# A change to a kernel

A Trainium2 kernel in raw Bass. Each change is traced through the code before it is run; then its result is given, and at the end why.

## The inputs

From the reference program:

~~~python
D_MODEL = 1024
BATCH = 1
SEQ = 512
DEPTH = 1
SSM_WIDTH = 512
SSM_GROUP = 16
SSM_GROUPS = SSM_WIDTH // SSM_GROUP
SSM_STATE = 64
DT_MIN = 0.001
DT_MAX = 0.1
N_HEADS = 8
N_KV_HEADS = 2
HEAD_DIM = 64
Q_PER_KV = N_HEADS // N_KV_HEADS
ATTN_WIDTH = N_HEADS * HEAD_DIM
KV_WIDTH = N_KV_HEADS * HEAD_DIM
WINDOW = 128
BLOCK = 128
SPLITS = (SSM_WIDTH,
          SSM_WIDTH + ATTN_WIDTH,
          SSM_WIDTH + ATTN_WIDTH + KV_WIDTH,
          SSM_WIDTH + ATTN_WIDTH + 2 * KV_WIDTH,
          SSM_WIDTH + ATTN_WIDTH + 2 * KV_WIDTH + D_MODEL)
IN_COLS = SSM_WIDTH + ATTN_WIDTH + 2 * KV_WIDTH + 2 * D_MODEL
N_GROUPS = 4
EXPERTS_PER_GROUP = 4
N_EXPERTS = N_GROUPS * EXPERTS_PER_GROUP
TOP_K = 2
D_EXPERT = 256
EPS = 1e-6
NEG = -1e30
kernel_name = "hybrid_s5_swa_sink_hmoe"
~~~

The reference program's inputs, by name, type and shape:

~~~text
x: float32 [1, 512, 1024]
norm_mix: float32 [1, 1024]
w_in: float32 [1, 1024, 3328]
ssm_lam_re: float32 [1, 32, 64]
ssm_lam_im: float32 [1, 32, 64]
ssm_log_dt: float32 [1, 32]
ssm_b_re: float32 [1, 32, 64, 16]
ssm_b_im: float32 [1, 32, 64, 16]
ssm_c_re: float32 [1, 32, 16, 64]
ssm_c_im: float32 [1, 32, 16, 64]
ssm_d: float32 [1, 512]
w_ssm_glu_val: float32 [1, 512, 1024]
w_ssm_glu_gate: float32 [1, 512, 1024]
q_norm: float32 [1, 64]
k_norm: float32 [1, 64]
attn_sinks: float32 [1, 8]
w_attn_up: float32 [1, 512, 1024]
w_out: float32 [1, 1024, 1024]
norm_ffn: float32 [1, 1024]
w_coarse: float32 [1, 1024, 4]
w_fine: float32 [1, 1024, 16]
w_expert_up: float32 [1, 16, 1024, 512]
w_expert_down: float32 [1, 16, 256, 1024]
~~~

## The kernel

This version passes the check below. Parts that the changes do not touch are left out, as marked.

~~~python
import math
from contextlib import ExitStack
import concourse.bass as bass
from concourse import mybir
F32 = mybir.dt.float32
F32R = mybir.dt.float32r
I32 = mybir.dt.int32
U32 = mybir.dt.uint32
ALU = mybir.AluOpType
ACT = mybir.ActivationFunctionType
AX_X = mybir.AxisListType.X
P = 128
# ... lines 13 to 19 left out
def hybrid_layer(nc, x, norm_mix, w_in, lam_re, lam_im, log_dt, b_re, b_im, c_re, c_im, d_skip,
                 w_glu_val, w_glu_gate, q_norm, k_norm, sinks, w_attn_up, w_out, norm_ffn,
                 w_coarse, w_fine, w_up, w_down, out):
    SEQ, D = x.shape[1], x.shape[2]
    DC = D // P
    TT = SEQ // P
    SSM_W = d_skip.shape[1]
    CT_ = SSM_W // P
    GROUPS, STATE = lam_re.shape[1], lam_re.shape[2]
    GCH = b_re.shape[3]
    ST = GROUPS * STATE // P
    SPC = ST // CT_
    SUB = 4
    CH = SEQ // SUB
    TCH = 2 * GCH
    HEADS, HD = sinks.shape[1], q_norm.shape[1]
    KVH = 2
    QPK = HEADS // KVH
    AW = HEADS * HD
    KW = KVH * HD
    NG = w_coarse.shape[2]
    NE = w_fine.shape[2]
    EPG = NE // NG
    DE = w_down.shape[2]
    UP_N = 2 * DE
    CAP = P
    MORE = SEQ // CAP - 1
    EARLY = 2
# ... lines 48 to 52 left out
    with ExitStack() as ctx:
        def sb(name, shape, dt=F32):
            return ctx.enter_context(nc.sbuf_tensor(name, shape, dt))
        def sem(name):
            return ctx.enter_context(nc.semaphore(name))
        SLOT = DC * 512
        DOWN = 2 * D
        SSM_FLOATS = 2 * 512 + 2 * 512 + 2 * SPC * (SUB + 1) * TCH + 512 + 2 * 512 + 2 * 512 + 2 * 512 + 6 * 512
        PIECE = DC * 256
        sizes = dict(raw=2 * PIECE, pair=4 * PIECE, ht=2 * SLOT, uz=CT_ * 512, qy=4 * 512, gs=SLOT, ga=SLOT, u4=ST * CH,
                     att=3 * 1024, v=TT * KW, kt=KVH * SEQ, ssm=max(SSM_FLOATS, 4 * DOWN))
# ... lines 64 to 66 left out
        arenas = [sb("arena_front", [P, n_front]), sb("arena_back", [P, sum(sizes.values()) - n_front])]
# ... lines 68 to 71 left out
        def part(name, start, size, /, **dims):
            o = at[name] + start
            v = arenas[0][:, o:o + size] if name in front else arenas[1][:, o - n_front:o - n_front + size]
            if dims:
                v = v.rearrange("row (%s) -> row %s" % (" ".join(dims), " ".join(dims)),
                                **{k: d for k, d in list(dims.items())[1:]})
            return v
# ... lines 79 to 95 stand in the diff
        uT = part("uz", 0, CT_ * 512, c=CT_, j=SUB, n=CH)
        zT = part("uz", 0, CT_ * 512, c=CT_, t=SEQ)
        qT = part("qy", 0, 4 * 512, h=4, t=SEQ)
        u4 = part("u4", 0, ST * CH, s=ST, n=CH)
# ... lines 100 to 106 left out
        def R(i):
            return part("att", i * P, P)[0:ST, :]
# ... lines 109 to 121 left out
        Ec, Es = spart("Ec", q=SPC, n=CH), spart("Es", q=SPC, n=CH)
        w1T = spart("w1T", f=2, q=SPC, n=P)
# ... lines 124 to 137 stand in the diff
        ones = sb("ones", [P, P])
        slot_no = sb("slot_no", [P, CAP])
        neg_dist = sb("neg_dist", [P, 2 * P])
        tok_id = sb("tok_id", [P, TT])
        e_no = sb("e_no", [P, NE])
        e_rev = sb("e_rev", [P, NE])
        par_i = sb("par_i", [P, 1], I32)
# ... lines 145 to 152 stand in the diff
        ssq = sb("ssq", [P, 2 * TT])
        rstd = sb("rstd", [P, 2 * TT])
# ... lines 155 to 157 left out
        prm = sb("prm", [P, 7, ST])
        b_raw = spart("Sre", 0, 512, f=2, s=ST, h=GCH)
        c_raw = spart("Sim", 0, 512, f=2, c=CT_, p=STATE)
        c_exp = part("ga", 0, 1024, f=2, c=CT_, g=2, p=STATE)
# ... lines 162 to 167 left out
        rw = sb("rw", [P, DC, NG + NE])
# ... lines 169 to 175 stand in the diff
        flag = sb("flag", [1, 1], I32)
        idx_all = sb("idx_all", [P, NE], U32)
        gate_all = sb("gate_all", [P, NE])
        idx = sb("idx", [P, 2], U32)
        gate = sb("gate", [P, 1])
# ... lines 181 to 183 left out
        pj = [bank("pj0"), bank("pj1")]
        tp = [bank("tp0"), bank("tp1")]
# ... lines 186 to 198 stand in the diff
        sq_done = sem("sq_done")
        var_done = sem("var_done")
        rstd_done = sem("rstd_done")
        xn_done = sem("xn_done")
        hT_done = sem("hT_done")
        pj_full, tp_full = sem("pj_full"), sem("tp_full")
        pj_free = [sem("pj_free0"), sem("pj_free1")]
        tp_free = [sem("tp_free0"), sem("tp_free1")]
# ... lines 207 to 212 left out
        prm_act, prm_dve = sem("prm_act"), sem("prm_dve")
        rows_done, prm_done, cexp_done, ct_done, bbd_done = (sem(n) for n in ("rows_done", "prm_done", "cexp_done", "ct_done", "bbd_done"))
# ... lines 215 to 219 left out
        z_sq, z_arg, z_th, z_done = (sem(n) for n in ("z_sq", "z_arg", "z_th", "z_done"))
        mg_full, mg_act, mg_free, merged_done = (sem(n) for n in ("mg_full", "mg_act", "mg_free", "merged_done"))
        x2_done = sem("x2_done")
        n2_done, h2T_done, lg_full = (sem(n) for n in ("n2_done", "h2T_done", "lg_full"))
# ... lines 224 to 227 left out
        pick_done, idx_full, idx_done = (sem(n) for n in ("pick_done", "idx_full", "idx_done"))
        gathered = [sem("gathered0"), sem("gathered1")]
        y_stored = [sem("y_stored0"), sem("y_stored1")]
        xt_full, xt_done, up_full, th_done, act_done = (sem(n) for n in ("xt_full", "xt_done", "up_full", "th_done", "act_done"))
        at_full, at_done, dn_full, y_scaled = (sem(n) for n in ("at_full", "at_done", "dn_full", "y_scaled"))
        o_pick, o_idxf, o_idx, o_gath, o_xt, o_xtd, o_up = (sem(n) for n in ("o_pick", "o_idxf", "o_idx", "o_gath", "o_xt", "o_xtd", "o_up"))
# ... lines 234 to 238 left out
        pj_order, tp_order = [], []
# ... lines 240 to 250 stand in the diff
        for i in range(2 * DC + 1):
# ... lines 252 to 261 left out
        n_pj, n_tp = len(pj_order), len(tp_order)
        def uses(order, key):
            n = order.index(key)
            return n, n % 2, n // 2
        KV0 = SSM_W + AW
        G0 = KV0 + 2 * KW
        pieces = [("in", 0), ("in", 256), ("in", KV0), ("in", SSM_W), ("in", SSM_W + 256)] + \
                 [("in", G0 + 256 * i) for i in range(DC)] + [("merge", P * m) for m in range(DC)] + \
# ... lines 270 to 277 stand in the diff
            if n < P_QKV:
                eng.wait_ge(pj_full, pj_order.index(("u", 2 * n + 1)) + 1)
            elif n < P_G:
                eng.wait_ge(pj_full, pj_order.index(("qkv", TT * (n - P_QKV + 1) - 1)) + 1)
            elif n < P_M:
                eng.wait_ge(pj_full, pj_order.index(("gate", 2 * (n - P_G) + 1)) + 1)
# ... lines 284 to 290 stand in the diff
            else:
                eng.wait_ge(low_done_v, on_dve.index(n) + 1)
        def piece_loads(n):
# ... lines 294 to 312 stand in the diff
            return part("att", (m % 2) * 1536, 1536, f=3, t=SEQ)
        def bc(v, shape):
            return v.broadcast_to(shape)
# ... lines 316 to 318 left out
        def _(sp):
            for t in range(TT):
                sp.dma_start(x_in[:, t, :], x[0, t * P:(t + 1) * P, :]).then_inc(x_loaded[t], 16)
            def load_piece(n):
                kind, c0 = pieces[n]
# ... lines 324 to 336 left out
            for f, m in enumerate((b_re, b_im)):
                v = m[0].rearrange("(s g) p h -> g p s h", g=2)
                for gl in range(2):
# ... lines 340 to 346 stand in the diff
                sp.dma_start(qg[h * HD:(h + 1) * HD, 1:2], k_norm[0].rearrange("(p o) -> p o", o=1)).then_inc(small_loaded, 16)
            sp.dma_start(sink[:], sinks[0:1, :].broadcast_to([P, HEADS])).then_inc(small_loaded, 16)
            sp.dma_start(rw[:, :, 0:NG], w_coarse[0].rearrange("(k p) n -> p k n", p=P)).then_inc(small_loaded, 16)
            sp.dma_start(rw[:, :, NG:NG + NE], w_fine[0].rearrange("(k p) n -> p k n", p=P)).then_inc(small_loaded, 16)
            load_piece(2)
            load_piece(3)
            sp.wait_ge(uT_done, CT_)
            for j in range(SUB):
                for q in range(SPC):
                    sp.dma_start(u4[j * TCH:(j + 1) * TCH, q::SPC, :],
                                 uT[q * TCH:(q + 1) * TCH, :, j, :]).then_inc(u4_loaded, 16)
# ... lines 358 to 378 stand in the diff
                    sp.dma_start(ring[r].rearrange("p (k n) -> p k n", k=DC),
# ... lines 380 to 402 left out
        def _(g):
            n_pool = [0]
            def link(ins):
                n_pool[0] += 1
                ins.then_inc(pool_chain, 1)
                g.wait_ge(pool_chain, n_pool[0])
# ... lines 409 to 411 left out
            g.affine_select(out=ident[:], in_=ident[:], compare_op=ALU.not_equal, fill=1.0, base=0,
                            pattern=[[-1, P]], channel_multiplier=1).then_inc(const_ready, 1)
            g.iota(par_i[:], pattern=[[0, 1]], base=0, channel_multiplier=1).then_inc(const_ready, 1)
            g.wait_ge(const_ready, 1)
            def inverse_root(dst, src, width, ready, n, done):
                g.wait_ge(ready, n)
# ... lines 418 to 423 stand in the diff
            g.iota(slot_no[:], pattern=[[1, CAP]], base=0, channel_multiplier=0,
                   allow_small_or_imprecise_dtypes=True).then_inc(const_ready, 1)
            g.iota(tok_id[:], pattern=[[P, TT]], base=0, channel_multiplier=1,
                   allow_small_or_imprecise_dtypes=True).then_inc(const_ready, 1)
# ... lines 428 to 520 left out
        def _(act):
# ... lines 522 to 547 stand in the diff
                act.activation(uT[:, c].rearrange("p j n -> p n j"), pj[b][:].rearrange("p (n j) -> p n j", j=SUB),
                               ACT.Copy).then_inc(pj_free[b], 1)
                act.wait_ge(pj_free[b], uses(pj_order, ("u", c))[2] + 1)
                act.sem_inc(uT_done, 1)
                if c == 2:
                    split_high(2)
            for j in range(3 * TT):
                n, b, _ = uses(pj_order, ("qkv", j))
# ... lines 556 to 644 left out
            for m in range(DC):
# ... lines 646 to 649 left out
                act.activation(merge_tmp(m)[:, 0, :], merge_banks(m)[0][:], ACT.Tanh, scale=0.25).then_inc(mg_act, 1)
                if m:
                    merged_high(m - 1)
            merged_high(DC - 1)
# ... lines 654 to 660 stand in the diff
                    act.dma_start(h2_rows[(t - 1) * P:t * P, :], xg[(t - 1) % 2]).then_inc(h2_stored[t - 1], 16)
            act.wait_ge(n2_done, TT)
            act.dma_start(h2_rows[(TT - 1) * P:, :], xg[(TT - 1) % 2]).then_inc(h2_stored[TT - 1], 16)
# ... lines 664 to 696 left out
            with act.If(over > 0):
                for b in range(2):
                    act.wait_ge(y_stored[b], 8 * NE)
                with act.Fori(0, MORE) as j:
                    with act.Fori(0, NE) as e:
# ... lines 702 to 706 left out
                        for h in range(2):
                            act.activation(y_out[0][:, h * 512:(h + 1) * 512], mb[h][:], ACT.Copy,
                                           scale=gate[:, 0:1]).then_inc(o_y, 1)
# ... lines 710 to 713 left out
        def _(v):
            n_dve = [0]
            def mark(ins):
                n_dve[0] += 1
                ins.then_inc(dve_chain, 1)
            def settle():
                v.wait_ge(dve_chain, n_dve[0])
            def link(ins):
                mark(ins)
                settle()
# ... lines 724 to 748 stand in the diff
            v.wait_ge(prm_act, 1)
            dt_bc = bc(ldt[:, 1, :].rearrange("s (g o) -> s g o", o=1), [ST, 2, STATE])
            g2 = lambda i: R(i).rearrange("s (g p) -> s g p", g=2)
            tt(g2(2), g2(0), dt_bc, ALU.mult).then_inc(prm_dve, 1)
# ... lines 753 to 755 left out
            link(stt(R(4), R(10), -TWO_PI_HIGH, R(3), ALU.mult, ALU.add))
            link(stt(R(4), R(10), -TWO_PI_LOW, R(4), ALU.mult, ALU.add))
# ... lines 758 to 797 stand in the diff
            settle()
            link(ts(R(17), R(13), 1.0, None, ALU.subtract))
# ... lines 800 to 805 left out
            mark(tt(R(20), R(20), R(21), ALU.subtract))
            settle()
# ... lines 808 to 815 stand in the diff
            for f in range(2):
# ... lines 817 to 820 left out
            n, b, used = uses(tp_order, ("prm",))
# ... lines 822 to 966 left out
            def scan_tile(c):
# ... lines 968 to 971 left out
                X, Y = (mb[i][:].rearrange("p (q n) -> p q n", q=SPC) for i in range(2))
# ... lines 973 to 1054 left out
            for m in range(DC):
# ... lines 1056 to 1063 left out
                v.sem_inc(mg_free, 1)
                link(stt(t3[:, 1, :], ts_gate[:, m, :], 1.0, t3[:, 1, :], ALU.add, ALU.mult))
                stt(t3[:, 1, :], t3[:, 1, :], 0.25, t3[:, 2, :], ALU.mult, ALU.add).then_inc(merged_done, 1)
                if m:
# ... lines 1068 to 1088 stand in the diff
            s_ = lambda i: rs_[:, i, :]
            col = lambda i: s_(i).rearrange("p (t o) -> p t o", o=1)
# ... lines 1091 to 1122 left out
            link(tt(s_(9), s_(8), s_(4), ALU.mult))
            link(tt(s_(10), s_(9), s_(6), ALU.mult))
# ... lines 1125 to 1132 stand in the diff
            link(ts(r(7), r(6), -float(4 * SEQ), float(4 * SEQ), ALU.mult, ALU.add))
            tt(pos[:].rearrange("p e t -> p t e"), r(10), r(7), ALU.add).then_inc(route_done, 1)
            v.wait_ge(route_done, 1)
            for e in range(NE):
                if e >= 2:
                    v.wait_ge(idx_full, e - 1)
                tt(pick[e % 2], bc(slot_no[:].rearrange("p (o n) -> p o n", o=1), [P, TT, CAP]),
                   bc(pos[:, e, :].rearrange("p (t o) -> p t o", o=1), [P, TT, CAP]), ALU.is_equal).then_inc(pick_done, 1)
                if e in (EARLY + 1, NE - 1):
# ... lines 1142 to 1150 stand in the diff
                link(tt(r(9), r(oh), r(10), ALU.mult))
                link(v.tensor_reduce(s_(12), r(9), AX_X, ALU.add))
# ... lines 1153 to 1156 left out
                link(v.tensor_copy(dest[:, k, :], s_(11)))
# ... lines 1158 to 1175 stand in the diff
                    rows_turned(1 - r_, i * 2 + (r_ + 2))
            swiglu(0, NE - 1)
# ... lines 1178 to 1180 left out
            with v.If(over > 0):
                for b in range(2):
                    v.wait_ge(y_stored[b], 8 * NE)
                with v.Fori(0, MORE) as j:
                    ts(pos[:], pos[:], float(-CAP), None, ALU.add).then_inc(o_pos, 1)
                    v.wait_ge(o_pos, j + 1)
                    v.sem_inc(gather_turn, 1)
                    with v.Fori(0, NE) as e:
                        tt(pick[0], bc(slot_no[:].rearrange("p (o n) -> p o n", o=1), [P, TT, CAP]),
                           bc(pos[:, bass.ds(e, 1), :].rearrange("p e (t o) -> p (e t) o", o=1), [P, TT, CAP]),
# ... lines 1191 to 1201 stand in the diff
                        stt(act_e[0], a1_e[0], 0.5, pj[0][:, DE:UP_N], ALU.mult, ALU.mult).then_inc(o_act, 1)
# ... lines 1203 to 1212 left out
        def _(pe):
            def fill(order, frees, key):
                n, b, used = uses(order, key)
                if used:
                    pe.wait_ge(frees[b], used)
                return b
# ... lines 1219 to 1232 left out
            def piece_ready(n):
                pe.wait_ge(high_done, n + 1)
# ... lines 1235 to 1241 stand in the diff
                w = piece_w(P_U + c // 2, k=DC, n=256)
                b = fill(pj_order, pj_free, ("u", c))
# ... lines 1244 to 1254 stand in the diff
                for k in range(2):
                    ins = pe.transpose(tp[b][:, k * P:(k + 1) * P],
                                       qk_nrm[j % 4][:, 2 * k:2 * k + 2, :].rearrange("p h d -> p (h d)"), ident[:])
                ins.then_inc(tp_full, 1)
            for j in range(3 * TT):
                if j % TT == 0:
                    piece_ready(P_QKV + j // TT)
                w = piece_w(P_QKV + j // TT, k=DC, n=256)
# ... lines 1263 to 1275 stand in the diff
                turn_qk(j)
# ... lines 1277 to 1395 left out
            def turn_norm2(t):
                pe.wait_ge(n2_done, t + 1)
                if t:
                    pe.wait_ge(h2T_done, 2 * t)
                else:
                    for b in range(2):
                        pe.wait_ge(tp_free[b], (n_tp + 1 - b) // 2)
                for f in range(2):
                    for k in range(4):
                        ins = pe.transpose(tp[f][:, k * P:(k + 1) * P], xg[t % 2][:, (4 * f + k) * P:(4 * f + k + 1) * P], ident[:])
                    ins.then_inc(tp_full, 1)
            def router(t):
                pe.wait_ge(h2T_done, 2 * (t + 1))
                for k in range(DC):
# ... lines 1410 to 1430 stand in the diff
            pe.matmul(sc[0][:, 0:TT * NE], before[:], flat(6), start=True, stop=False)
            pe.matmul(sc[0][:, 0:TT * NE], ones[:], flat(7), start=False, stop=True).then_inc(lg_full, 1)
            pe.matmul(mb[0][:, 0:NE], ones[:], cnt[:], start=True, stop=True).then_inc(lg_full, 1)
# ... lines 1434 to 1443 stand in the diff
                for f in range(2):
                    if not (isinstance(e, int) and e == 0):
                        pe.wait_ge(xt_done, e * 2 + (f - 1))
# ... lines 1447 to 1458 left out
            def turn_act(n4, e):
                e4 = (n4 + 3) % 4
# ... lines 1461 to 1500 left out
            with pe.If(over > 0):
                w = ring[0].rearrange("p (k n) -> p k n", k=DC)
                with pe.Fori(0, MORE) as j:
                    with pe.Fori(0, NE) as e:
# ... lines 1505 to 1511 stand in the diff
                        for k in range(DC):
                            ins = pe.transpose(tp[k // 4][:, (k % 4) * P:(k % 4 + 1) * P], xg[0][:, k * P:(k + 1) * P], ident[:])
                        ins.then_inc(o_xt, 1)
                        pe.wait_ge(o_xtd, (b + 1) * 2)
# ... lines 1516 to 1531 left out
_OUTS = [((1, 512, 1024), 'float32')]
# ... lines 1533 to 1548 left out
    got = tuple(r.results[0][f"out_{i}_dram"] for i in range(len(_OUTS)))
    return got[0]
~~~

## The check

Each version is built for the chip and then run in the instruction-level simulator with its race detector on. The run must end, and the outputs must be finite and agree with the reference within bounds. A version can fail by a data race, a semaphore race, a deadlock, NaN or inf, wrong values, a read of memory that it has not written, or a refusal by the build. The simulator fills memory that was never written with NaN and refuses most reads of bytes that still belong to an earlier tile. The race detector takes semaphore waits and drains, with what follows from them, as order. Queue order serves between TensorE's matmuls and transposes, except in the row-tile case below; on another engine it does not order a compute instruction's write after an earlier compute instruction's read, whatever the distance. It also counts as data races, when nothing orders them, two engines on one PSUM bank and 32-partition quadrant, reads included; two matmuls from different row tiles of one tiling mode into one bank and quadrant; and two Pool instructions in which different Q7 cores both read or both write the same 16 partitions, the cores being counted from each operand's start partition. A wait on an engine's compute instruction covers its earlier compute instructions. Most reads of SBUF or PSUM bytes last written under another tensor's name are refused, padding included.

## Change 1, to the kernel above

~~~diff
--- before.py
+++ after.py
@@ -79,17 +79,19 @@
         def rounded(name, where, start, shape):
             return nc.alloc_sbuf_tensor_at(name, shape, F32R, offset=arena_at + 4 * (at[where] + start))
         raw = [part("raw", s * PIECE, PIECE) for s in range(2)]
-        w_high = [rounded(f"w_high{s}", "pair", 2 * s * PIECE, [P, PIECE]) for s in range(2)]
-        w_low = [rounded(f"w_low{s}", "pair", (2 * s + 1) * PIECE, [P, PIECE]) for s in range(2)]
+        places = [("pair", 0), ("pair", 2 * PIECE), ("ht", 0), ("ht", 2 * PIECE)]
+        w_high = [rounded(f"w_high{s}", name, o, [P, PIECE]) for s, (name, o) in enumerate(places)]
+        w_low = [rounded(f"w_low{s}", name, o + PIECE, [P, PIECE]) for s, (name, o) in enumerate(places)]
         h_high = rounded("h_high", "ht", 0, [P, DC, SEQ])
         h_low = rounded("h_low", "ht", SLOT, [P, DC, SEQ])
         m_high = rounded("m_high", "gs", 0, [P, DC, SEQ])
         m_low = rounded("m_low", "ga", 0, [P, DC, SEQ])
-        ring = [part("raw", 0, SLOT), part("ht", 0, SLOT), part("pair", 0, SLOT), part("pair", SLOT, SLOT)]
+        ring = [part("pair", 0, SLOT), part("pair", SLOT, SLOT), part("ht", 0, SLOT), part("ht", SLOT, SLOT)]
         down = [part("ssm", s * DOWN, DOWN, k=2, n=D) for s in range(4)]
         x_in = part("gs", 0, SLOT, t=TT, d=D)
         xn = part("ga", 0, SLOT, t=TT, d=D)
-        h_tmp = [part("kt", 512 * i, 512, k=4, n=P) for i in range(2)]
+        mix_gain = part("qy", 0, D)
+        ffn_gain = part("kt", 0, D)
         x2 = part("uz", 0, SLOT, t=TT, d=D)
         ts_gate = part("gs", 0, SLOT, m=DC, t=SEQ)
         ta_gate = part("ga", 0, SLOT, m=DC, t=SEQ)
@@ -124,14 +126,14 @@
         w1 = spart("w1", f=2, q=SPC, i=SUB, c=TCH)
         tb = [spart(f"t{i}", q=SPC, n=CH) for i in range(4)]
         Sre, Sim = spart("Sre", q=SPC, n=CH), spart("Sim", q=SPC, n=CH)
-        xg = [part("ht", SLOT + D * i, D) for i in range(2)]
-        xgT = [part("ht", SLOT + 2 * D + D * i, D, k=DC, n=P) for i in range(2)]
+        xg = [part("raw", D * i, D) for i in range(2)]
+        xgT = [part("raw", 2 * D + D * i, D, k=DC, n=P) for i in range(2)]
         y_out = [part("gs", D * i, D) for i in range(2)]
         th_e = [part("gs", 2048 + 256 * i, 256) for i in range(2)]
         a1_e = [part("gs", 2560 + 256 * i, 256) for i in range(2)]
         act_e = [part("gs", 3072 + 256 * i, 256) for i in range(2)]
         actT = [part("gs", 3584 + 256 * i, 256, k=2, n=P) for i in range(2)]
-        pick = [part("u4", 512 * i, 512, t=TT, n=CAP) for i in range(2)]
+        pick = [rounded(f"pick{i}", "u4", 512 * i, [P, TT, CAP])[:] for i in range(2)]
         gath = [part("pair", D * i, D) for i in range(2 * TT)]
         ident = sb("ident", [P, P])
         before = sb("before", [P, P])
@@ -145,8 +147,6 @@
         par = sb("par", [P, 3])
         half_col = sb("half_col", [P, 16])
         halfpi = sb("halfpi", [P, 1])
-        g_mix = sb("g_mix", [P, DC])
-        g_ffn = sb("g_ffn", [P, DC])
         d_col = sb("d_col", [P, CT_])
         qg = sb("qg", [P, 3])
         sink = sb("sink", [P, HEADS])
@@ -169,7 +169,7 @@
         rt = part("att", 0, 12 * TT * NE, f=12, t=TT, e=NE)
         lg = part("att", 768, TT * (NG + NE), t=TT, n=NG + NE)
         rs_ = sb("rs_", [P, 16, TT])
-        tg = part("att", 1024, NE * TT * 2, e=NE, t=TT, n=2)
+        tg = rounded("tg", "att", 1024, [P, NE, TT, 4])
         pos = sb("pos", [P, NE, TT])
         cnt = sb("cnt", [P, NE])
         flag_f = sb("flag_f", [P, 1])
@@ -186,13 +186,14 @@
         sc = [bank("sc0"), bank("sc1")]
         mb = [bank("m0"), bank("m1")]
         const_ready = sem("const_ready")
-        small_loaded, rows_loaded, gain_loaded = sem("small_loaded"), sem("rows_loaded"), sem("gain_loaded")
+        small_loaded, rows_loaded = sem("small_loaded"), sem("rows_loaded")
+        mix_gain_loaded, ffn_gain_loaded = sem("mix_gain_loaded"), sem("ffn_gain_loaded")
         x_loaded = [sem(f"x_loaded{t}") for t in range(TT)]
         x_again = sem("x_again")
         ring_loaded = [sem(f"ring_loaded{s}") for s in range(4)]
         raw_loaded = [sem("raw_loaded0"), sem("raw_loaded1")]
         high_done, low_done_v, low_done_p = sem("high_done"), sem("low_done_v"), sem("low_done_p")
-        ht_tmp_done, h_high_done = sem("ht_tmp_done"), sem("h_high_done")
+        h_high_done = sem("h_high_done")
         zy_high, zy_low = sem("zy_high"), sem("zy_low")
         m_high_done, m_low_done = sem("m_high_done"), sem("m_low_done")
         down_loaded = [sem(f"down_loaded{s}") for s in range(4)]
@@ -240,11 +241,9 @@
         for t in range(TT):
             tp_order += [("h", t, f) for f in range(2)]
         pj_order += [("u", c) for c in range(CT_)]
-        tp_order += [("prm",)]
+        tp_order += [("prm",), ("ct", 0), ("ct", 1)]
         for j in range(3 * TT):
             pj_order += [("qkv", j)]
-            if j == 0:
-                tp_order += [("ct", 0), ("ct", 1)]
             if j >= 2:
                 tp_order += [("qkt", j - 2)]
         tp_order += [("qkt", j) for j in range(3 * TT - 2, 3 * TT)]
@@ -270,8 +269,11 @@
                  [("out", 256 * i) for i in range(D // 256)]
         NP = len(pieces)
         P_U, P_QKV, P_G, P_M, P_OUT = 0, 2, 5, 5 + DC, 5 + 2 * DC
-        on_pool = [n for n in range(NP) if P_G <= n < P_M]
+        NOUT = NP - P_OUT
+        on_pool = [n for n in range(NP) if n == 0 or P_G <= n < P_M]
         on_dve = [n for n in range(NP) if n not in on_pool]
+        def split_place(n):
+            return n % 2 if n < P_OUT + 2 else 2 + n % 2
         def piece_size(n):
             return 3 * 512 if pieces[n][0] == "merge" else PIECE
         def piece_used(eng, n):
@@ -284,7 +286,7 @@
             elif n < P_OUT:
                 eng.wait_ge(mg_full, 3 * (n - P_M + 1))
             else:
-                eng.wait_ge(pj_full, n_pj + TT * (n - P_OUT + 1))
+                eng.wait_ge(pj_full, n_pj + NOUT * (TT - 1) + n - P_OUT + 1)
         def low_ready(eng, n):
             if n in on_pool:
                 eng.wait_ge(low_done_p, on_pool.index(n) + 1)
@@ -294,19 +296,22 @@
             return sum(16 * (3 if pieces[j][0] == "merge" else 1) for j in range(n % 2, n + 1, 2))
         def split_high(n):
             nc.scalar.wait_ge(raw_loaded[n % 2], piece_loads(n))
-            if n >= 2:
+            if n >= P_OUT + 2:
+                piece_used(nc.scalar, P_OUT - 1)
+            elif n >= 2:
                 piece_used(nc.scalar, n - 2)
             z = piece_size(n)
-            nc.scalar.activation(w_high[n % 2][:, 0:z], raw[n % 2][:, 0:z], ACT.Copy).then_inc(high_done, 1)
+            nc.scalar.activation(w_high[split_place(n)][:, 0:z], raw[n % 2][:, 0:z], ACT.Copy).then_inc(high_done, 1)
         def split_low(eng, n):
             eng.wait_ge(high_done, n + 1)
             z = piece_size(n)
-            eng.tensor_tensor(w_low[n % 2][:, 0:z], raw[n % 2][:, 0:z], w_high[n % 2][:, 0:z].bitcast(F32), ALU.subtract
+            s = split_place(n)
+            eng.tensor_tensor(w_low[s][:, 0:z], raw[n % 2][:, 0:z], w_high[s][:, 0:z].bitcast(F32), ALU.subtract
                               ).then_inc(low_done_p if n in on_pool else low_done_v, 1)
         def piece_w(n, /, **dims):
             z = piece_size(n)
             pat = "p (%s) -> p %s" % (" ".join(dims), " ".join(dims))
-            return [w[n % 2][:, 0:z].rearrange(pat, **dims) for w in (w_high, w_low)]
+            return [w[split_place(n)][:, 0:z].rearrange(pat, **dims) for w in (w_high, w_low)]
         def merge_banks(m):
             return [pj[0], sc[0], mb[0]] if m % 2 == 0 else [pj[1], sc[1], mb[1]]
         def merge_tmp(m):
@@ -340,7 +345,6 @@
                     sp.dma_start(b_raw[gl * STATE:(gl + 1) * STATE, f], v[gl]).then_inc(small_loaded, 16)
             for f, m in enumerate((c_re, c_im)):
                 sp.dma_start(c_raw[:, f], m[0].rearrange("(c g) h p -> (g h) c p", c=CT_)).then_inc(small_loaded, 16)
-            sp.dma_start(g_ffn[:], norm_ffn[0].rearrange("(k p) -> p k", p=P)).then_inc(small_loaded, 16)
             sp.dma_start(d_col[:], d_skip[0].rearrange("(k p) -> p k", p=P)).then_inc(small_loaded, 16)
             for h in range(2):
                 sp.dma_start(qg[h * HD:(h + 1) * HD, 0:1], q_norm[0].rearrange("(p o) -> p o", o=1)).then_inc(small_loaded, 16)
@@ -358,21 +362,15 @@
             for n in range(4, NP):
                 if n == P_OUT:
                     sp.wait_ge(zy_low, 2)
+                    sp.dma_start(ffn_gain, norm_ffn[0:1, :].broadcast_to([P, D])).then_inc(ffn_gain_loaded, 16)
                     sp.dma_start(x2[:, :, :], x[0].rearrange("(t p) d -> p t d", p=P)).then_inc(x_again, 16)
                 load_piece(n)
             for e in range(4):
-                if e == 0:
-                    for n in range(NP - 2, NP):
-                        low_ready(sp, n)
-                elif e == 1:
-                    piece_used(sp, P_OUT - 1)
-                else:
-                    piece_used(sp, max(n for n in range(NP) if n % 2 == e % 2))
+                sp.dma_start(down[e], w_down[0, e].rearrange("(k p) n -> p k n", p=P)).then_inc(down_loaded[e], 16)
+            for e in range(4):
+                piece_used(sp, P_OUT + e)
                 sp.dma_start(ring[e].rearrange("p (k n) -> p k n", k=DC),
                              w_up[0, e].rearrange("(k p) n -> p k n", p=P)).then_inc(ring_loaded[e], 16)
-                if e == 0:
-                    sp.wait_ge(z_done, CT_)
-                sp.dma_start(down[e], w_down[0, e].rearrange("(k p) n -> p k n", p=P)).then_inc(down_loaded[e], 16)
             with sp.Fori(0, NE // 4 - 1) as i:
                 for r in range(4):
                     sp.wait_ge(up_full, i * 4 + (r + 1))
@@ -418,6 +416,7 @@
                 g.tensor_tensor(dst, src, half_col[:, 0:width], ALU.pow).then_inc(done, 1)
             for t in range(TT):
                 inverse_root(rstd[:, t:t + 1], ssq[:, t:t + 1], 1, var_done, t + 1, rstd_done)
+            split_low(g, 0)
             link(g.memset(ones[:], 1.0))
             g.affine_select(out=before[:], in_=ones[:], compare_op=ALU.is_gt, fill=0.0, base=0,
                             pattern=[[1, P]], channel_multiplier=-1).then_inc(const_ready, 1)
@@ -522,26 +521,27 @@
             act.dma_start(R(0), lam_re[0].rearrange("(s g) p -> s (g p)", g=2)).then_inc(rows_loaded, 16)
             act.dma_start(R(1), lam_im[0].rearrange("(s g) p -> s (g p)", g=2)).then_inc(rows_loaded, 16)
             act.dma_start(ldt[:, 0, :], log_dt[0].rearrange("(s g) -> s g", g=2)).then_inc(rows_loaded, 16)
-            act.dma_start(g_mix[:], norm_mix[0].rearrange("(k p) -> p k", p=P)).then_inc(gain_loaded, 16)
+            act.dma_start(mix_gain, norm_mix[0:1, :].broadcast_to([P, D])).then_inc(mix_gain_loaded, 16)
             act.wait_ge(rows_loaded, 16 * 3)
             act.activation(ldt[:, 1, :], ldt[:, 0, :], ACT.Exp).then_inc(prm_act, 1)
             act.wait_ge(prm_dve, 1)
             act.activation(R(5), R(2), ACT.Exp).then_inc(prm_act, 1)
             act.activation(R(6), R(2), ACT.Exp, scale=float(SUB)).then_inc(prm_act, 1)
-            split_high(0)
             for t in range(TT):
                 act.wait_ge(x_loaded[t], 16)
                 act.activation(xn[:, t, :], x_in[:, t, :], ACT.Square, accum_out=ssq[:, t:t + 1]).then_inc(sq_done, 1)
-                if t == 0:
-                    act.wait_ge(prm_dve, 2)
-                    act.wait_ge(const_ready, 2)
-                    act.activation(R(7), R(4), ACT.Sin).then_inc(prm_act, 1)
-                    act.activation(R(8), R(9), ACT.Sin, scale=-1.0, bias=halfpi[0:ST, :]).then_inc(prm_act, 1)
-            split_high(1)
+            act.wait_ge(prm_dve, 2)
+            act.wait_ge(const_ready, 2)
+            act.activation(R(7), R(4), ACT.Sin).then_inc(prm_act, 1)
+            act.activation(R(8), R(9), ACT.Sin, scale=-1.0, bias=halfpi[0:ST, :]).then_inc(prm_act, 1)
             for n in range(2 * TT):
-                act.wait_ge(ht_tmp_done, n + 1)
                 t, f = n // 2, n % 2
-                act.activation(h_high[:, 4 * f:4 * f + 4, t * P:(t + 1) * P], h_tmp[f], ACT.Copy).then_inc(h_high_done, 1)
+                m, b, _ = uses(tp_order, ("h", t, f))
+                act.wait_ge(tp_full, m + 1)
+                act.activation(h_high[:, 4 * f:4 * f + 4, t * P:(t + 1) * P], tp[b][:].rearrange("p (k n) -> p k n", k=4),
+                               ACT.Copy).then_inc(h_high_done, 1)
+                if n in (TT - 1, 2 * TT - 1):
+                    split_high(n // TT)
             for c in range(CT_):
                 n, b, _ = uses(pj_order, ("u", c))
                 act.wait_ge(pj_full, n + 1)
@@ -654,7 +654,7 @@
             for n in range(P_OUT + 1, NP):
                 split_high(n)
             for t in range(TT):
-                act.wait_ge(x2_done, 3 * TT + t + 1)
+                act.wait_ge(x2_done, NOUT * (t + 1))
                 act.activation(part("att", t % 2 * D, D), x2[:, t, :], ACT.Square, accum_out=ssq[:, TT + t:TT + t + 1]).then_inc(sq_done, 1)
                 if t:
                     act.wait_ge(n2_done, t)
@@ -724,25 +724,26 @@
             tt, ts, stt = v.tensor_tensor, v.tensor_scalar, v.scalar_tensor_tensor
             def scale_tile(t):
                 v.wait_ge(rstd_done, t + 1)
-                ts(xn[:, t, :], x_in[:, t, :], rstd[:, t:t + 1], None, ALU.mult).then_inc(xn_done, 1)
+                stt(xn[:, t, :], x_in[:, t, :], rstd[:, t:t + 1], mix_gain, ALU.mult, ALU.mult).then_inc(xn_done, 1)
             def norm2(t):
                 v.wait_ge(sq_done, TT + t + 1)
                 mean_var(ssq[:, TT + t:TT + t + 1], D)
                 v.wait_ge(rstd_done, TT + t + 1)
                 if t == 0:
-                    v.wait_ge(mg_full, 3 * DC)
+                    v.wait_ge(ffn_gain_loaded, 16)
+                    for n in range(NP - 2, NP):
+                        low_ready(v, n)
                 if t >= 2:
                     v.wait_ge(h2_stored[t - 2], 16)
                     v.wait_ge(tp_full, n_tp + 2 * (t - 1))
-                ts(xg[t % 2], x2[:, t, :], rstd[:, TT + t:TT + t + 1], None, ALU.mult).then_inc(n2_done, 1)
+                stt(xg[t % 2], x2[:, t, :], rstd[:, TT + t:TT + t + 1], ffn_gain, ALU.mult, ALU.mult).then_inc(n2_done, 1)
             def norm2_turned(t):
                 if t >= 2:
                     v.wait_ge(lg_full, t - 1)
                 for f in range(2):
                     v.wait_ge(tp_full, n_tp + 2 * t + f + 1)
-                    tt(xgT[t % 2][:, 4 * f:4 * f + 4, :], tp[f][:].rearrange("p (k n) -> p k n", k=4), gain[f],
-                       ALU.mult).then_inc(h2T_done, 1)
-            gain = [bc(g_ffn[:, 4 * f:4 * f + 4].rearrange("p (k o) -> p k o", o=1), [P, 4, P]) for f in range(2)]
+                    v.tensor_copy(xgT[t % 2][:, 4 * f:4 * f + 4, :], tp[f][:].rearrange("p (k n) -> p k n", k=4)
+                                  ).then_inc(h2T_done, 1)
             def mean_var(dst, n):
                 ts(dst, dst, 1.0 / n, EPS, ALU.mult, ALU.add).then_inc(var_done, 1)
             v.wait_ge(rows_loaded, 16 * 3)
@@ -758,40 +759,27 @@
             link(ts(R(4), R(4), 3.1415925, -3.1415925, ALU.min, ALU.max))
             link(ts(R(9), R(4), -1.0, None, ALU.mult))
             tt(R(9), R(9), R(4), ALU.max).then_inc(prm_dve, 1)
-            for t in range(TT):
-                v.wait_ge(sq_done, t + 1)
-                mean_var(ssq[:, t:t + 1], D)
-                if t == 0:
-                    mark(tt(R(11), R(0), R(0), ALU.mult))
-                    link(tt(R(12), R(1), R(1), ALU.mult))
-                    link(tt(R(11), R(11), R(12), ALU.add))
-                    link(v.reciprocal(R(12), R(11)))
-                if t > 0:
-                    scale_tile(t - 1)
-            scale_tile(TT - 1)
-            v.wait_ge(gain_loaded, 16)
             def turned_low(n):
                 t, f = n // 2, n % 2
+                _, b, _ = uses(tp_order, ("h", t, f))
                 v.wait_ge(h_high_done, n + 1)
                 hs = (slice(None), slice(4 * f, 4 * f + 4), slice(t * P, (t + 1) * P))
-                tt(h_low[hs], h_tmp[f], h_high[hs].bitcast(F32), ALU.subtract).then_inc(hT_done, 1)
-            for n in range(2 * TT):
-                t, f = n // 2, n % 2
-                m, b, used = uses(tp_order, ("h", t, f))
-                if n >= 2:
-                    turned_low(n - 2)
-                    v.wait_ge(hT_done, n - 1)
-                v.wait_ge(tp_full, m + 1)
-                tt(h_tmp[f], tp[b][:].rearrange("p (k n) -> p k n", k=4),
-                   bc(g_mix[:, 4 * f:4 * f + 4].rearrange("p (k o) -> p k o", o=1), [P, 4, P]),
-                   ALU.mult).then_inc(tp_free[b], 1)
-                v.wait_ge(tp_free[b], used + 1)
-                v.sem_inc(ht_tmp_done, 1)
-                if n == 1:
-                    split_low(v, 0)
-            for n in range(2 * TT - 2, 2 * TT):
-                turned_low(n)
-            split_low(v, 1)
+                tt(h_low[hs], tp[b][:].rearrange("p (k n) -> p k n", k=4), h_high[hs].bitcast(F32), ALU.subtract
+                   ).then_inc(tp_free[b], 1)
+            v.wait_ge(mix_gain_loaded, 16)
+            for t in range(TT + 2):
+                if t < TT:
+                    v.wait_ge(sq_done, t + 1)
+                    mean_var(ssq[:, t:t + 1], D)
+                if t >= 2:
+                    turned_low(2 * t - 4)
+                    turned_low(2 * t - 3)
+                if 1 <= t <= TT:
+                    scale_tile(t - 1)
+            mark(tt(R(11), R(0), R(0), ALU.mult))
+            link(tt(R(12), R(1), R(1), ALU.mult))
+            link(tt(R(11), R(11), R(12), ALU.add))
+            link(v.reciprocal(R(12), R(11)))
             v.wait_ge(prm_act, 5)
             mark(tt(R(13), R(5), R(8), ALU.mult))
             mark(tt(R(14), R(5), R(7), ALU.mult))
@@ -808,8 +796,9 @@
             mark(tt(R(15), R(18), R(12), ALU.mult))
             link(tt(R(16), R(20), R(12), ALU.mult))
             v.sem_inc(rows_done, 1)
+            split_low(v, 1)
             v.wait_ge(const_ready, 4)
-            v.wait_ge(small_loaded, 16 * 15)
+            v.wait_ge(small_loaded, 16 * 14)
             link(ts(par_i[:], par_i[:], GCH, None, ALU.bitwise_and))
             link(ts(par[:, 0:1], par_i[:], 0.0, None, ALU.is_gt))
             link(ts(par[:, 1:2], par[:, 0:1], -1.0, 1.0, ALU.mult, ALU.add))
@@ -1068,21 +1057,20 @@
                     merged_low(m - 1)
             merged_low(DC - 1)
             v.wait_ge(x_again, 16)
-            for p_ in range(NP - P_OUT):
-                for t in range(TT):
-                    n = TT * p_ + t
+            for t in range(TT):
+                for p_ in range(NOUT):
+                    n = NOUT * t + p_
                     v.wait_ge(pj_full, n_pj + n + 1)
                     xs = x2[:, t, p_ * 256:(p_ + 1) * 256]
                     stt(xs, pj[n % 2][:, 0:256], 0.5, xs, ALU.mult, ALU.add).then_inc(x2_done, 1)
-                    if t == 0 and P_OUT + p_ + 1 < NP:
+                    if t == 0 and p_ + 1 < NOUT:
                         split_low(v, P_OUT + p_ + 1)
-                    if p_ == NP - P_OUT - 1 and t >= 1:
+                    if t and p_ == 0:
                         norm2(t - 1)
-                    if p_ == NP - P_OUT - 1 and t >= 2:
-                        norm2_turned(t - 2)
+                    if t and p_ == NOUT // 2:
+                        norm2_turned(t - 1)
             norm2(TT - 1)
-            for t in range(TT - 2, TT):
-                norm2_turned(t)
+            norm2_turned(TT - 1)
             v.wait_ge(lg_full, TT)
             link(v.tensor_copy(lg[:], sc[0][:, 0:TT * (NG + NE)].rearrange("p (t n) -> p t n", t=TT)))
             r = lambda i, n=NE: rt[:, i, :, 0:n]
@@ -1125,8 +1113,11 @@
             link(tt(r(8), r(3), bc(col(9), [P, TT, NE]), ALU.mult))
             link(tt(r(9), r(5), bc(col(10), [P, TT, NE]), ALU.mult))
             ev = lambda w: w.rearrange("p t e -> p e t")
-            mark(tt(tg[:, :, :, 1], ev(r(8)), ev(r(9)), ALU.add))
-            mark(v.tensor_copy(tg[:, :, :, 0], bc(tok_id[:, :].rearrange("p (o t) -> p o t", o=1), [P, NE, TT])))
+            link(tt(r(8), r(8), r(9), ALU.add))
+            for n in (0, 3):
+                mark(v.tensor_copy(tg[:, :, :, n], bc(tok_id[:, :].rearrange("p (o t) -> p o t", o=1), [P, NE, TT])))
+            link(v.tensor_copy(tg[:, :, :, 1], ev(r(8))))
+            mark(tt(tg[:, :, :, 2], ev(r(8)), tg[:, :, :, 1].bitcast(F32), ALU.subtract))
             settle()
             v.wait_ge(lg_full, TT + 1)
             link(v.tensor_copy(r(10), sc[0][:, 0:TT * NE].rearrange("p (t e) -> p t e", t=TT)))
@@ -1142,9 +1133,21 @@
                     k = 0 if e < NE - 1 else 1
                     lo, hi = (0, EARLY) if k == 0 else (EARLY, NE)
                     v.wait_ge(idx_full, hi)
-                    got = sc[k][:, 128:128 + 2 * (hi - lo)].rearrange("p (e n) -> p n e", n=2)
-                    v.tensor_copy(idx_all[:, lo:hi], got[:, 0, :])
-                    v.tensor_copy(gate_all[:, lo:hi], got[:, 1, :]).then_inc(idx_done, 1)
+                    got = sc[k][:, 128:128 + 4 * (hi - lo)].rearrange("p (e n) -> p e n", n=4)
+                    v.tensor_copy(idx_all[:, lo:hi], got[:, :, 0])
+                    v.tensor_reduce(gate_all[:, lo:hi], got[:, :, 1:3], AX_X, ALU.add).then_inc(idx_done, 1)
+            def rows_turned(e4, n):
+                for f in range(2):
+                    v.wait_ge(xt_full, n * 2 + (f - 1))
+                    v.tensor_copy(xgT[e4 % 2][:, 4 * f:4 * f + 4, :], tp[f][:].rearrange("p (k n) -> p k n", k=4)
+                                  ).then_inc(xt_done, 1)
+            def swiglu(e4, n):
+                b = e4 % 2
+                v.wait_ge(th_done, n)
+                stt(a1_e[b], th_e[b], 1.0, pj[b][:, 0:DE], ALU.add, ALU.mult).then_inc(act_done, 1)
+                v.wait_ge(act_done, n * 2 - 1)
+                stt(act_e[b], a1_e[b], 0.5, pj[b][:, DE:UP_N], ALU.mult, ALU.mult).then_inc(act_done, 1)
+            rows_turned(0, 1)
             for k, oh in enumerate((3, 5)):
                 link(tt(r(8), r(oh), bc(e_no[:].rearrange("p (o n) -> p o n", o=1), [P, TT, NE]), ALU.mult))
                 link(v.tensor_reduce(s_(11), r(8), AX_X, ALU.add))
@@ -1158,18 +1161,6 @@
             v.wait_ge(lg_full, TT + 2)
             link(v.tensor_reduce(flag_f[:], mb[0][:, 0:NE], AX_X, ALU.max))
             v.tensor_scalar(flag[0:1, 0:1], flag_f[0:1, 0:1], float(CAP), None, ALU.is_gt).then_inc(flag_done, 1)
-            def rows_turned(e4, n):
-                for f in range(2):
-                    v.wait_ge(xt_full, n * 2 + (f - 1))
-                    tt(xgT[e4 % 2][:, 4 * f:4 * f + 4, :], tp[f][:].rearrange("p (k n) -> p k n", k=4), gain[f],
-                       ALU.mult).then_inc(xt_done, 1)
-            def swiglu(e4, n):
-                b = e4 % 2
-                v.wait_ge(th_done, n)
-                stt(a1_e[b], th_e[b], 1.0, pj[b][:, 0:DE], ALU.add, ALU.mult).then_inc(act_done, 1)
-                v.wait_ge(act_done, n * 2 - 1)
-                stt(act_e[b], a1_e[b], 0.5, pj[b][:, DE:UP_N], ALU.mult, ALU.mult).then_inc(act_done, 1)
-            rows_turned(0, 1)
             with v.Fori(0, NE // 2 - 1) as i:
                 for r_ in range(2):
                     swiglu(r_, i * 2 + (r_ + 1))
@@ -1191,11 +1182,11 @@
                            ALU.is_equal).then_inc(o_pick, 1)
                         v.wait_ge(o_idxf, j * NE + e + 1)
                         v.tensor_copy(idx[:, 0:1], sc[0][:, 128:129])
-                        v.tensor_copy(gate[:, 0:1], sc[0][:, 129:130]).then_inc(o_idx, 1)
+                        v.tensor_reduce(gate[:, 0:1], sc[0][:, 129:131], AX_X, ALU.add).then_inc(o_idx, 1)
                         v.wait_ge(o_xt, j * NE + e + 1)
                         for f in range(2):
-                            tt(xgT[0][:, 4 * f:4 * f + 4, :], tp[f][:].rearrange("p (k n) -> p k n", k=4), gain[f],
-                               ALU.mult).then_inc(o_xtd, 1)
+                            v.tensor_copy(xgT[0][:, 4 * f:4 * f + 4, :], tp[f][:].rearrange("p (k n) -> p k n", k=4)
+                                          ).then_inc(o_xtd, 1)
                         v.wait_ge(o_th, j * NE + e + 1)
                         stt(a1_e[0], th_e[0], 1.0, pj[0][:, 0:DE], ALU.add, ALU.mult).then_inc(o_act, 1)
                         v.wait_ge(o_act, (j * NE + e) * 2 + 1)
@@ -1235,7 +1226,8 @@
                 low_ready(pe, n)
             both = lambda hl, *ix: tuple(x[(slice(None),) + ix] for x in hl)
             h_hl = (h_high, h_low)
-            pe.wait_ge(hT_done, 2 * TT)
+            for b in range(2):
+                pe.wait_ge(tp_free[b], TT)
             for c in range(CT_):
                 if c % 2 == 0:
                     piece_ready(P_U + c // 2)
@@ -1244,11 +1236,19 @@
                 c0 = c % 2 * P
                 product(pj[b][:], [(both(w, k, slice(c0, c0 + P)), both(h_hl, k, slice(None))) for k in range(DC)]
                         ).then_inc(pj_full, 1)
-            b = fill(tp_order, tp_free, ("prm",))
-            pe.wait_ge(rows_done, 1)
-            for i, src in enumerate((13, 14, 15, 16, 6, 8, 7)):
-                ins = pe.transpose(tp[b][:, i * ST:(i + 1) * ST], R(src), ident[0:ST, 0:ST])
-            ins.then_inc(tp_full, 1)
+                if c == 0:
+                    b = fill(tp_order, tp_free, ("prm",))
+                    pe.wait_ge(rows_done, 1)
+                    for i, src in enumerate((13, 14, 15, 16, 6, 8, 7)):
+                        ins = pe.transpose(tp[b][:, i * ST:(i + 1) * ST], R(src), ident[0:ST, 0:ST])
+                    ins.then_inc(tp_full, 1)
+                if c == 2:
+                    pe.wait_ge(cexp_done, 1)
+                    for f in range(2):
+                        b = fill(tp_order, tp_free, ("ct", f))
+                        for g in range(CT_):
+                            ins = pe.transpose(tp[b][:, g * P:(g + 1) * P], c_exp[:, f, g].rearrange("p g s -> p (g s)"), ident[:])
+                        ins.then_inc(tp_full, 1)
             def turn_qk(j):
                 pe.wait_ge(qk_norm, j + 1)
                 b = fill(tp_order, tp_free, ("qkt", j))
@@ -1263,13 +1263,6 @@
                 b = fill(pj_order, pj_free, ("qkv", j))
                 tok = slice(j % TT * P, (j % TT + 1) * P)
                 product(pj[b][:, 0:256], [(both(h_hl, k, tok), both(w, k, slice(None))) for k in range(DC)]).then_inc(pj_full, 1)
-                if j == 0:
-                    pe.wait_ge(cexp_done, 1)
-                    for f in range(2):
-                        b = fill(tp_order, tp_free, ("ct", f))
-                        for c in range(CT_):
-                            ins = pe.transpose(tp[b][:, c * P:(c + 1) * P], c_exp[:, f, c].rearrange("p g s -> p (g s)"), ident[:])
-                        ins.then_inc(tp_full, 1)
                 if j >= 2:
                     turn_qk(j - 2)
             for j in range(3 * TT - 2, 3 * TT):
@@ -1410,21 +1403,22 @@
                     ins = pe.matmul(sc[0][:, t * (NG + NE):(t + 1) * (NG + NE)], xgT[t % 2][:, k, :], rw[:, k, :],
                                     start=k == 0, stop=k == DC - 1)
                 ins.then_inc(lg_full, 1)
-            for p_ in range(NP - P_OUT):
-                piece_ready(P_OUT + p_)
-                w = piece_w(P_OUT + p_, k=DC, n=256)
-                for t in range(TT):
-                    n = TT * p_ + t
+            for t in range(TT):
+                for p_ in range(NOUT):
+                    if t == 0:
+                        piece_ready(P_OUT + p_)
+                    w = piece_w(P_OUT + p_, k=DC, n=256)
+                    n = NOUT * t + p_
                     if n >= 2:
                         pe.wait_ge(x2_done, n - 1)
                     product(pj[n % 2][:, 0:256], [(both(m_hl, k, slice(t * P, (t + 1) * P)), both(w, k, slice(None))) for k in range(DC)]
                             ).then_inc(pj_full, 1)
-                    if p_ == NP - P_OUT - 1 and t >= 2:
-                        turn_norm2(t - 2)
-                        router(t - 2)
-            for t in range(TT - 2, TT):
-                turn_norm2(t)
-                router(t)
+                    if t and p_ == NOUT // 2 - 1:
+                        turn_norm2(t - 1)
+                    if t and p_ == NOUT - 1:
+                        router(t - 1)
+            turn_norm2(TT - 1)
+            router(TT - 1)
             pe.wait_ge(r_pe, 1)
             pe.wait_ge(const_ready, 10)
             flat = lambda i: rt[:, i].rearrange("p t e -> p (t e)")
@@ -1434,10 +1428,10 @@
             pe.wait_ge(route_done, 1)
             for e in range(NE):
                 k = 0 if e < EARLY else 1
-                c0 = 128 + 2 * (e - EARLY * k)
+                c0 = 128 + 4 * (e - EARLY * k)
                 pe.wait_ge(pick_done, e + 1)
                 for t in range(TT):
-                    ins = pe.matmul(sc[k][:, c0:c0 + 2], pick[e % 2][:, t, :], tg[:, e, t, :], start=t == 0, stop=t == TT - 1)
+                    ins = pe.matmul(sc[k][:, c0:c0 + 4], pick[e % 2][:, t, :], tg[:, e, t, :], start=t == 0, stop=t == TT - 1)
                 ins.then_inc(idx_full, 1)
             def turn_rows(e4, e, n_rows):
                 pe.wait_ge(gathered[e4 % 2], n_rows)
@@ -1505,7 +1499,7 @@
                         b = j * NE + e
                         pe.wait_ge(o_pick, b + 1)
                         for t in range(TT):
-                            ins = pe.matmul(sc[0][:, 128:130], pick[0][:, t, :],
+                            ins = pe.matmul(sc[0][:, 128:132], pick[0][:, t, :],
                                             tg[:, bass.ds(e, 1), t, :].rearrange("p e n -> p (e n)"), start=t == 0, stop=t == TT - 1)
                         ins.then_inc(o_idxf, 1)
                         pe.wait_ge(o_gath, (b + 1) * 16)
~~~

### Trace

1. The diff in order, without judgement.
- `places`, `w_high`, `w_low`: two pairs become four, two in "pair" and two in "ht". `ring` becomes pair 0, pair SLOT, ht 0, ht SLOT.
- `mix_gain` (in "qy") and `ffn_gain` (in "kt") replace `h_tmp`, `g_mix` and `g_ffn`. `xg` and `xgT` move to "raw". `pick` and `tg` become F32R, and `tg` gets four columns.
- Semaphores: `gain_loaded` and `ht_tmp_done` go; `mix_gain_loaded` and `ffn_gain_loaded` come.
- `tp_order`: ct follows prm at once. `NOUT`, `on_pool`, `split_place` and `piece_used` for the out pieces change.
- SP: `ffn_gain` load, the down loads first, the ring loads with new waits.
- Pool: `split_low(g, 0)`. ACT: `h_high` straight from `tp`; Sin and splits moved.
- DVE: gain folded into scaling; `turned_low` from PSUM; out loop with t outermost; index and gate taken from four columns; `rows_turned` earlier.
- PE: prm and ct turns inside the u loop; out loop with t outermost; index matmuls four wide.

2. Sizes: D = 1024, so DC = 8, PIECE = 2048 and SLOT = 4096 floats. "pair" is 4 * PIECE = 8192 and "ht" is 2 * SLOT = 8192. Place 0 is pair 0..4095 (high, then low), place 1 is pair 4096..8191, place 2 is ht 0..4095, place 3 is ht 4096..8191. All fit. `ring[e]` covers exactly place e.

3. Front phase: can it stall? DVE runs t = 0..5, scaling tile t-1 at trip t and running `turned_low(2t-4)`, `turned_low(2t-3)` from t = 2. Tile 0 is scaled at t = 1, turned by PE, copied by ACT (`h_high_done`), then lowered at t = 2. Each bank is freed by `turned_low`, whose increment on `tp_free[b]` follows ACT's read through `h_high_done`. PE waits `tp_free[b] >= TT` = 4 on each bank, which is four tiles of one half each. The final count matches.

4. Pieces 0 and 1: ACT splits piece 0 at n = 3 and piece 1 at n = 7. Pool lowers piece 0 after its four inverse roots, and DVE lowers piece 1 after `rows_done`. PE's first u product needs piece 0 only, and its prm turn needs `rows_done`, raised before `split_low(v, 1)`. ACT reaches n = 7 with no need of PE's u products. No cycle shows. `small_loaded` drops by one DMA (`g_ffn`), 15 to 14; this matches.

5. ct turns after c = 2 wait `cexp_done` and the tp banks. The DVE lines that evacuate prm and ct are left out, so only the matching key order in `tp_order` can be set down: prm, ct 0, ct 1 on both sides.

6. Out pieces: P_OUT = 5 + 2 * 8 = 21, NOUT = 4, NP = 25. `return n % 2 if n < P_OUT + 2 else 2 + n % 2` gives 21 → place 1, 22 → place 0, 23 → place 3, 24 → place 2. Splits 23 and 24 wait `piece_used(nc.scalar, P_OUT - 1)`, that is `mg_full` 24, past the last merge product, which comes after the gate products that read `h_high` and `h_low` in the same PE order. Splits 21 and 22 wait on pieces 19 and 20. The writes into the places are ordered.

7. When is each place last read? PE now runs t outermost, with `n = NOUT * t + p_`, so every piece is read in t = 3. Piece 21 is last read by n = 12, piece 22 by n = 13, piece 23 by n = 14, piece 24 by n = 15; each then lifts `pj_full` to n_pj + n + 1. `piece_used` waits `n_pj + NOUT * (TT - 1) + n - P_OUT + 1`: n_pj + 13, 14, 15, 16 for pieces 21 to 24. As a function of the piece it is right.

8. Do the ring loads wait for the piece that sits in their bytes? SP has:
`piece_used(sp, P_OUT + e)` then `sp.dma_start(ring[e]...`.
- e = 0: waits piece 21 (n_pj + 13), writes pair 0..4095, which is place 0, held by piece 22. Piece 22 is read by product n = 13, which raises n_pj + 14. The wait is one product short.
- e = 1: waits n_pj + 14, writes place 1 (piece 21, done at 13). Safe.
- e = 2: waits n_pj + 15, writes place 2 (piece 24, read until n_pj + 16). One short.
- e = 3: waits n_pj + 16, writes place 3 (piece 23). Safe.
The order would agree only if P_OUT were even; it is 21.

9. Does anything else order the e = 0 DMA after product n = 13? Beside loads that wait at most on `uT_done` or `zy_low`, SP's earlier items are the piece loads, which wait on raw slots, and the down loads, which SP does not wait on. `x2_done` and `low_ready` are PE-side and reach SP nowhere between the last piece load and the ring loads. Product n = 13 reads `w_high[0]` and `w_low[0]` through `piece_w(22)` for k = 0..7, while the DMA writes the same bytes. The Trainium skill on DMA states that any semaphore wait happens on the issuing sequencer before dispatch, so the printed wait is the only fence. Nothing makes PE wait on `ring_loaded` before n = 13 either, since that product belongs to the out loop. The pair is unordered on every schedule.

10. Remaining places. `xg` in raw: `norm2(0)` runs at t = 1, p_ = 0 after `low_ready(v, 23)` and `low_ready(v, 24)`; DVE issued those splits at t = 0, and each low split follows its high split, so both raw readers are done. The stall check: PE turns tile 0 after t = 1, p_ = 1; DVE copies it at p_ = 2; `router(0)` waits after p_ = 3. No cycle.

11. Index path: `tg` holds 16 * 4 * 4 = 256 floats at att 1024..1279, beyond `lg` (768..847). Columns are 0 token, 1 high gate, 2 low gate, 3 filler, all written under `tg` before `route_done`; column 2 reads column 1 after `link`. The `sc` columns reach 128 + 56 = 184. The reduction over `1:3` sums high and low. Closed.

12. Gains: `ffn_gain` in "kt" and the down loads in "ssm" follow `zy_low` >= 2; the earlier readers of those bytes stand largely in left-out lines and are not judged.

13. Ranking: the fault in step 8 is certain, first at ring slot 0 against PE's t = 3, p_ = 1 product, then at slot 2 against p_ = 3. Wrong values could follow from it, but the missing order itself is what the race detector should report. The forecast is a data race in SBUF between SP's `ring[0]` load and TensorE's reads of `w_high0` and `w_low0`.

Verdict before the run: it fails with a data race (chance of passing: 4 in 100).

### Result

The version failed with a data race.

~~~text
RaceCondition: Single-core race (core 0)
WRITE(arena_front) without proper synchronization with prior op READ(w_high0_49) which is PE instruction #1750, but this WRITE is only synchronized with PE instructions through #1747. The current op is SDMA packets on HWDGE queue of SP (qSPDynamicHW) engines 0,1,2,3,4,5,6,7,8,9,10,11,12,13,14,15 (#81 on engine 0).
Prior Instruction I-5213 :  PE Matmult out=[dt.float32@pj1_set:[[512, 128], [1, 256]]] in=[dt.float32r@w_high0_49_set:[[2048, 128], [1, 256]], dt.float32r@m_low_60_set+384:[[4096, 128], [1, 128]]] start_tensor_calc=False stop_tensor_calc=False tile_size=(128, 128) tile_position=(0, 0) 
Current Instruction I-174 :  SP DMACopy wait:S[pj_full]>=53 out=[dt.float32@arena_front_set+4096:[[20480, 128], [512, 8], [1, 512]]] in=[dt.float32@in_w_expert_up_dram_set:[[512, 128], [65536, 8], [1, 512]]] queue=qSPDynamicHW mode=Copy oob_is_err=True cce_op=AluOpType.bypass single_packet=False ant_dge_precooked=True  update:S[ring_loaded0]+=16
~~~

## Trying a fix

Step 8 found this: the DMA at arena_front+4096 is `ring[0]`, its wait `pj_full`>=53 is piece 21's count, and Matmult #1750 reads `w_high0` for piece 22, beyond #1747. Slot 2 has the same slip. Each load needs the count of the piece whose `split_place` is e.

~~~diff
--- before.py
+++ after.py
@@ -369,5 +369,5 @@
                 sp.dma_start(down[e], w_down[0, e].rearrange("(k p) n -> p k n", p=P)).then_inc(down_loaded[e], 16)
             for e in range(4):
-                piece_used(sp, P_OUT + e)
+                piece_used(sp, next(n for n in range(P_OUT, NP) if split_place(n) == e))
                 sp.dma_start(ring[e].rearrange("p (k n) -> p k n", k=DC),
                              w_up[0, e].rearrange("(k p) n -> p k n", p=P)).then_inc(ring_loaded[e], 16)
~~~

Slots 0 to 3 now wait for pieces 22, 21, 24 and 23, so `pj_full` is awaited at 54, 53, 56 and 55. Each count covers the last product that reads the place, and all four are reached without any ring load, so no stall arises. The remaining risk is a second fault that the first hid, in the moved `xg`, the down loads without `z_done`, or the shared bytes behind left-out lines. Chance of passing: 73 in 100.

The patched version passed the check.

The pass confirms that the waits on pieces 22, 21, 24 and 23 order all four ring loads in the simulator; the patched version was not run on a chip. It cures the fault at slots 0 and 2 with no order beyond need there. SP reaches slots 1 and 3 only after the larger counts of the slots before them, 54 and 56. In the failing version those two counts were the slots' own waits, so neither load is held to a higher count than before. No part of the change is given up. No run named or tested slot 2 alone.

## Why change 1 failed

The wait of a load, or an earlier one on its engine, must cover the last matmul that reads the bytes that the load overwrites, so it has to be checked by place and not only by position in the loop. The rule comes from the code and is borne out by the message.

Before the change, `ring[0]` lay in raw behind `low_ready`, and `ring[1]` in "ht" behind the last merge piece. `ring[2]` and `ring[3]` waited on the last piece with `n % 2 == e % 2`, which was the piece in their bytes.

A chip is exposed too: nothing else orders the DMA, so weights can change under the matmul (not run).

The trace in hindsight. Step 8 decided it: it worked out the place of each piece and found e = 0 one product short. Step 7's counts n_pj + 13 to 16 hold.

Step 9 is false in "`x2_done` and `low_ready` are PE-side": `norm2` calls `low_ready(v, n)` on DVE, and ACT waits `x2_done`. Its conclusion stands, since SP waits on neither between the last piece load and the ring loads.

Steps 5 and 12 left matters open on left-out lines, and step 6 took the order of gate products before merges from PE lines not printed. The patched version's pass settles these for the simulator only.

To carry over. When buffers are reused by a load that waits per item, and the items need not lie in the places in loop order, work out the place of each item with the real base index. Then check that each wait covers the last read of the item held in the bytes overwritten; a wait for a later product covers it too.
